# One trunk step: three sequence mixers, memory attention and feed-forward

A Trainium2 kernel in Tile, and a series of changes to it. Each change is traced through the code, then its result is given.

The kernel takes 1024 prompt tokens and 8 sample tokens through three mixers (gated linear attention, a gated recurrence and sliding-window attention), an output projection, attention over memory, and a feed-forward part. The 1032 columns are worked in three groups of 344, and dense products use activations and weights split into high and low `F32R` halves on `PE`. `ACT` evaluates table functions and copies, `DVE` and `POOL` do elementwise work, and DMA queues bring weight blocks into the `ws` slots, from which `halves` fills the `wh` and `wl` slots. Side work is written as generators that `pump` advances between dense matmuls, with `flag` keys and modelled slots deciding when each may continue. On the chip, semaphores derived from the tracked reads and writes of each tile order the engines.

## The inputs

The reference program's inputs, by name, type and shape:

~~~text
x_prompt: float32 [1, 1024, 1024]
x_sample: float32 [8, 1, 1024]
mem_prompt: float32 [1, 256, 1024]
state_gla: float32 [1, 8, 4, 48, 96]
state_rg_h: float32 [1, 8, 384]
state_rg_conv: float32 [1, 8, 3, 384]
cache_swa_k: float32 [1, 8, 128, 2, 64]
cache_swa_v: float32 [1, 8, 128, 2, 64]
cache_mem_k: float32 [1, 8, 256, 4, 64]
cache_mem_v: float32 [1, 8, 256, 4, 64]
g_mix: float32 [1, 1024]
w_in: float32 [1, 1024, 2448]
gla_w_gate2: float32 [1, 16, 192]
gla_b_gate: float32 [1, 192]
gla_g_out: float32 [1, 96]
rg_conv_w: float32 [1, 4, 384]
rg_conv_b: float32 [1, 384]
rg_w_a: float32 [1, 4, 96, 96]
rg_b_a: float32 [1, 384]
rg_w_x: float32 [1, 4, 96, 96]
rg_b_x: float32 [1, 384]
rg_lam: float32 [1, 384]
swa_g_q: float32 [1, 64]
swa_g_k: float32 [1, 64]
swa_sinks: float32 [1, 4]
w_out: float32 [1, 1024, 1024]
g_mem_x: float32 [1, 1024]
g_mem_m: float32 [1, 1024]
mem_w_q: float32 [1, 1024, 256]
mem_w_kv: float32 [1, 1024, 512]
mem_g_q: float32 [1, 64]
mem_g_k: float32 [1, 64]
mem_w_o: float32 [1, 256, 1024]
g_ffn: float32 [1, 1024]
ffn_w1: float32 [1, 1024, 4096]
ffn_w2: float32 [1, 4096, 1024]
~~~

## The kernel

This version passes the check below. Parts that the changes do not touch are left out, as marked.

~~~python
import math
from contextlib import ExitStack, contextmanager
import numpy as np
import concourse.bass as bass
import concourse.tile as tile
from concourse import mybir
from concourse._compat import with_exitstack
F32 = mybir.dt.float32
F32R = mybir.dt.float32r
U8 = mybir.dt.uint8
AF = mybir.ActivationFunctionType
ALU = mybir.AluOpType
AX = mybir.AxisListType
MUL, ADD, SUB, MAX, MIN = ALU.mult, ALU.add, ALU.subtract, ALU.max, ALU.min
ORDER = mybir.DependencyInfo(mybir.DependencyClass.NoSync, mybir.DependencyReason.SCHED_ONLY)
TABLES = {AF.Ln: "natural_log_exp_and_others", AF.Tanh: "exp_and_others"}
D = 1024
NP = 1024
NS = 8
N = NP + NS
GW = N // 3
G3 = 3 * GW
EPS = 1e-6
DFF = 4096
LEVELS = (64, 32, 16, 8, 4, 2, 1)
CHUNKS = (6, 6, 5, 5, 5, 5)
NSTAGE, NSPLIT = 3, 3
SLOTS = {"ws": (512, NSTAGE), "wh": (1024, NSPLIT), "wl": (1024, NSPLIT), "v": (3584, 1), "q": (2076, 5), "u": (1032, 2), "d": (2064, 2), "e": (2064, 2),
         "g": (1472, 1)}
BANKS = {"d": 2, "a": 1, "b": 2, "c": 2}
LIFT_W, LIFT_E = 300, 300
PACE = {"in": {"share": 0.85, "look": 1e9}, "mid": {"share": 1.1, "look": 1e9}, "mem": {"share": 0.85, "look": 1e9}}
CREDIT = 2000
RXF = -1
BIAS = {"ry_gen": 10000, "swa_tile": 10000}
PRIO = {"gla_out": 50, "rg_gen": -50, "ry_gen": -500, "sv_out": 100, "swa_stats": 200, "swa_tile": 1000}
@with_exitstack
def trunk_step(ctx: ExitStack, tc: tile.TileContext, I: dict, O: list, dbg=None):
    nc = tc.nc
    PE, ACT, DVE, POOL, SP = nc.tensor, nc.scalar, nc.vector, nc.gpsimd, nc.sync
    if dbg is not None and "trace" in dbg:
        PE, ACT, DVE, POOL, SP = (dbg["trace"](e) for e in (PE, ACT, DVE, POOL, SP))
    cst = ctx.enter_context(tc.tile_pool(name="cst", bufs=1))
    arena = ctx.enter_context(tc.tile_pool(name="arena", bufs=1))
    big = ctx.enter_context(tc.tile_pool(name="big", bufs=1))
    sml = ctx.enter_context(tc.tile_pool(name="sml", bufs=1))
    psd = ctx.enter_context(tc.tile_pool(name="psd", bufs=1, space=bass.MemoryType.PSUM))
    (y_prompt, y_sample, gla_sp, gla_ss, rgh_p, rgh_s, rgc_p, rgc_s,
     swk_p, swk_s, swv_p, swv_s, memk_p, memv_p) = O
    def note(t, tag, n):
        if dbg is not None and "tags" in dbg:
            dbg["tags"][getattr(t, "name", None) or t.tensor.name] = (tag, n)
        return t
    slots = {tag: [0.0] * SLOTS[tag][1] for tag in "vqudeg"}
    def T(tag, w, name, dt=F32):
        n = SLOTS[tag][1]
        if tag in slots and cur[0] is main:
            pump(lambda: slots[tag])
            assert slots[tag], (tag, name)
            slots[tag].remove(min(slots[tag]))
        return note(big.tile([128, SLOTS[tag][0]], dt, tag=tag, bufs=n, name=name), tag, n)[:, :w]
    def v3(ap, a):
        return ap.rearrange("p (a b) -> p a b", a=a)
    def sm(name, w, bufs=2, p=128, dt=F32):
        return note(sml.tile([p, w], dt, tag=name, bufs=bufs, name=name), name, bufs)
    def bank(tag, w, name):
        return note(psd.tile([128, w], F32, tag=tag, bufs=BANKS[tag], name=name), "ps_" + tag, BANKS[tag])
    def psD(name):
        return bank("d", 512, name)
    def psA(name):
        return bank("a", 1024, name)
    def psB(name):
        return bank("b", 512, name)
    def psC(name):
        return bank("c", 512, name)
    lifted = [0]
    @contextmanager
    def lift(n):
        tc.cur_priority -= n
        lifted[0] += n
        yield
        tc.cur_priority += n
        lifted[0] -= n
    clk = {"pe": 0.0, "act": 0.0, "dve": 0.0}
    class Stream:
        def __init__(self, g=None, t=0.0):
            self.g, self.t, self.need, self.wait = g, t, (), 0.0
            name = g.__name__ if g else ""
            self.bias, self.prio = BIAS.get(name, 0), PRIO.get(name, 0)
# ... lines 90 to 92 left out
    def spend(eng, ns):
        if eng == "pe":
            pace["credit"] += ns * pace["share"] if cur[0] is main else -ns
            pace["credit"] = min(pace["credit"], CREDIT)
        s = max(clk[eng], 0.0 if cur[0] is main and eng == "pe" else cur[0].t)
        clk[eng] = s + ns
        cur[0].t = s + ns + 60.0
    def size(ap):
        n = 1
        for s in ap.shape[1:]:
            n *= s
        return n
    def mm(out, lhsT, rhs, start=True, stop=True):
        PE.matmul(out, lhsT, rhs, start=start, stop=stop)
        n = size(rhs)
        spend("pe", n / 2.4 if rhs.dtype == F32R and n >= 256 else max(64.0, n * 4 / 2.4))
    def tr(out, in_):
        k = in_.shape[0]
        PE.transpose(out, in_, ident[:k, :k])
        spend("pe", max(64.0, k * 2 / 2.4))
    table = {"last": None, "func": None}
    def follow(ins):
        if table["last"] is not None:
            tc.add_manual_dep(ins, table["last"].name, ORDER, reason="table")
        table["last"] = ins
    def act(out, in_, func, **kw):
        spend("act", 190 + 0.72 * size(in_))
        if func not in (AF.Ln, AF.Tanh):
            return ACT.activation(out, in_, func, **kw)
        if func != table["func"]:
            follow(ACT.preload_act_table_set(TABLES[func]).ins)
            table["func"] = func
        ins = ACT.activation(out, in_, func, **kw)
        follow(ins.ins)
        return ins
    def tt(out, a, b, op):
        spend("dve", 62 + 1.04 * size(out))
        return DVE.tensor_tensor(out, a, b, op=op)
    def ts(out, a, s1, s2=None, op0=MUL, op1=None):
        spend("dve", 62 + 0.6 * size(out))
        if op1 is None:
            DVE.tensor_scalar(out, a, s1, None, op0=op0)
        else:
            DVE.tensor_scalar(out, a, s1, s2, op0=op0, op1=op1)
    def stt(out, a, s, b, op0, op1, **kw):
        spend("dve", 62 + 1.04 * size(out))
        DVE.scalar_tensor_tensor(out, a, s, b, op0=op0, op1=op1, **kw)
    def reduce_(out, in_, op):
        spend("dve", 62 + 1.04 * size(in_))
        DVE.tensor_reduce(out, in_, axis=AX.X, op=op)
    def copy(out, in_):
        spend("dve", 62 + 1.04 * size(out))
        DVE.tensor_copy(out, in_)
    def f32(ap):
        return ap.bitcast(F32)
    def f32r(ap):
        return ap.bitcast(F32R)
    def rsqrt_few(out, ss, scale, tmp):
        ts(tmp, ss, scale, EPS, MUL, ADD)
        e = mhalf[:out.shape[0], 0:1] if len(out.shape) == 2 else mhalf[:out.shape[0], 0:1, None]
        cur[0].t += 400 + 166 * size(out)
        POOL.tensor_tensor(out, tmp, e.to_broadcast(list(out.shape)), op=ALU.pow)
    def rsqrt(out, ss, scale, tmp):
        ts(tmp, ss, scale, EPS, MUL, ADD)
        act(out, tmp, AF.Ln)
        act(out, out, AF.Exp, scale=-0.5)
        stt(tmp, tmp, -0.5, out, MUL, MUL)
        tt(tmp, tmp, out, MUL)
        stt(out, tmp, 1.5, out, ADD, MUL)
    marks = {}
    def mark(key, ins):
        marks[key] = ins.ins
    def late(ins, key):
        tc.add_manual_dep(ins.ins, marks[key].name, ORDER, reason="late")
    done = {}
    streams = []
    def flag(key):
        done[key] = cur[0].t
    uses = {}
    def release(tag, key=None, n=1):
        uses[key] = uses.get(key, 0) + 1
        if key is None or uses[key] == n:
            slots[tag].append(cur[0].t)
    def ready(e):
# ... lines 177 to 187 left out
    def advance(e):
# ... lines 189 to 199 left out
        cur[0] = main
    def pump(until=None):
        while streams:
            best = None
            for e in streams:
                r = ready(e)
                if r is not None and (best is None or r + e.bias < best[0] + best[1].bias):
                    best = r, e
            if until is None and (best is None or pace["credit"] < 0 or best[0] > clk["pe"] + pace["look"]):
                break
            if until is not None and until():
                break
            clk["pe"] = max(clk["pe"], best[0])
            n, lifted[0] = lifted[0], 0
            tc.cur_priority += n
            with lift(best[1].prio):
                advance(best[1])
            tc.cur_priority -= n
            lifted[0] = n
    def drain():
        pump(lambda: False)
        assert not streams, [(e.g.__name__, [k for k in e.need if k not in done and not slots.get(k)]) for e in streams]
    def spawn(g):
        streams.append(Stream(g, clk["pe"]))
    def groups_of(t):
        return range(tok(t).start // GW, (tok(t).stop - 1) // GW + 1)
    def tiles_of(g):
        return [t for t in range(9) if g in groups_of(t)]
    def gs(g):
        return slice(g * GW, (g + 1) * GW)
    def tok(t):
        return slice(NS + t * 128, NS + t * 128 + 128) if t < 8 else slice(0, NS)
    ident = cst.tile([128, 128], F32, name="ident")
    ones = cst.tile([128, 128], F32, name="ones")
    bones = cst.tile([128, 128], F32, name="bones")
    mhalf = cst.tile([128, 1], F32, name="mhalf")
# ... lines 236 to 244 left out
    GMX, GMM, GFF, CW, CB, BA, BX, LAM, BG, GO, SGQ, SGK, MGQ, MGK = (
        0, 8, 16, 24, 36, 39, 42, 45, 48, 50, 53, 54, 55, 56)
    NR = 57
    PRM = cst.tile([128, NR], F32, name="PRM")
    def param_loads(pr):
        def pld(row, n, name):
            SP.dma_start(pr[row:row + n, :], I[name].rearrange("o (i p) -> (o i) p", p=128))
        def frag(row, c0, n, ap):
            SP.dma_start(pr[row:row + 1, c0:c0 + n], ap)
        SP.dma_start(pr[CW:CW + 12, :], I["rg_conv_w"].rearrange("o j (i p) -> (o j i) p", p=128))
# ... lines 255 to 273 left out
    XH = arena.tile([128, 8, N], F32R, name="XH")
    XL = arena.tile([128, 8, N], F32R, name="XL")
    XHf = f32(XH)
    stat = cst.tile([128, 12], F32, name="stat")
    rs1 = cst.tile([128, 12], F32, name="rs1")
    rtmp = cst.tile([128, 12], F32, name="rtmp")
    def halves(hi, lo, src):
        act(hi, src, AF.Copy)
        tt(lo, src, f32(hi), SUB)
    class Blk:
        def __init__(self, loads, nk, width=128, zero=()):
            self.loads, self.nk, self.width, self.zero = loads, nk, width, zero
            self.kh = 512 // width
            self.halves = -(-nk // self.kh)
            self.st, self.hi, self.lo = [], None, None
# ... lines 289 to 299 left out
        def split(self):
            if self.hi is None:
                self.hi = v3(T("wh", self.nk * self.width, "wh", F32R), self.nk)
                self.lo = v3(T("wl", self.nk * self.width, "wl", F32R), self.nk)
            ka, kb, st = self.st[self.cut]
            halves(self.hi[:, ka:kb], self.lo[:, ka:kb], st)
# ... lines 306 to 325 left out
    def drop(e):
        if e in order:
            order.remove(e)
            held["split"] -= isinstance(e, Blk)
            e.hi = e.lo = e.st = None
            feed()
    def wcols(name, spans, zero=(), nk=8, k0=0, width=128):
        w = I[name][0, 128 * k0:128 * (k0 + nk)].rearrange("(k p) c -> p k c", p=128)
        return Blk([(0, nk, (0, 128), (d, d + n), w[:, :, s:s + n]) for d, s, n in spans], nk, width, zero)
    def dense(ps, terms):
        n = len(terms)
        for i, (wh, wl, xh, xl) in enumerate(terms):
            mm(ps, wh, xh, start=(i == 0), stop=False)
            mm(ps, wh, xl, start=False, stop=False)
            mm(ps, wl, xh, start=False, stop=(i == n - 1))
            if cur[0] is main:
                pump()
    def x_terms(b, g):
        return [(b.hi[:, k], b.lo[:, k], XH[:, k, gs(g)], XL[:, k, gs(g)]) for k in range(8)]
    def win_q(ft):
        sp = [(0, 96 * ft, 48), (64, 96 * ft + 48, 48)] + ([(48, 768, 16)] if ft == 0 else [])
        return wcols("w_in", sp, [(112, 16)] + ([] if ft == 0 else [(48, 16)]))
    def win_k(ft):
        return wcols("w_in", [(0, 192 + 96 * ft, 48), (64, 240 + 96 * ft, 48)], [(48, 16), (112, 16)])
    def win_c(c0):
        return wcols("w_in", [(0, c0, 128)])
    def win_v(half, kk):
        sp = [(0, 384, 256)] if half == 0 else [(0, 640, 128), (128, 2320, 128)]
        return wcols("w_in", sp, nk=4, k0=4 * kk, width=256)
    def load_x(t, x, c=slice(0, D)):
        n = 128 if t < 8 else NS
        src = I["x_prompt"][0][t * 128:(t + 1) * 128, c] if t < 8 else I["x_sample"].rearrange("b o d -> (b o) d")[:, c]
        SP.dma_start(x[:n], src)
    def bcast_row(row, name):
        p = psA(name)
        for h in range(2):
            mm(p[:, 512 * h:512 * h + 512], ones[0:1, :], row[0:1, 512 * h:512 * h + 512])
        return p
    def xnorm(t, x, GB):
        n = 128 if t < 8 else NS
        j, xv = XL[:n, :, tok(min(t, 7))], v3(x[:n], 8)
        act(j, xv, AF.Square, accum_out=stat[:n, t:t + 1])
        rsqrt_few(rs1[:n, t:t + 1], stat[:n, t:t + 1], 1.0 / D, rtmp[:n, t:t + 1])
        stt(x[:n], x[:n], rs1[:n, t:t + 1], GB[:n], MUL, MUL)
    def xform(t, x):
        n = 128 if t < 8 else NS
        for h in range(2):
            p = psB("xtp")
            for k in range(4):
                tr(p[:, k * 128:k * 128 + n], x[:n, (4 * h + k) * 128:(4 * h + k + 1) * 128])
            halves(XH[:, 4 * h:4 * h + 4, tok(t)], XL[:, 4 * h:4 * h + 4, tok(t)], v3(p, 4)[:, :, :n])
    hb = cst.tile([128, 6], F32, name="hb")
    sp4 = cst.tile([128, 3], F32, name="sp4")
    nsp4 = cst.tile([128, 3], F32, name="nsp4")
    spt = cst.tile([128, 4, 3], F32, name="spt")
    qsc = cst.tile([128, 2], F32, name="qsc")
    gkq = cst.tile([128, 2], F32, name="gkq")
    gq8 = cst.tile([128, 2], F32, name="gq8")
    hgo = cst.tile([128, 3], F32, name="hgo")
    tiny = cst.tile([128, 1], F32, name="tiny")
# ... lines 386 to 389 left out
    def derive():
        ts(hb, PRM[:, BA:BA + 6], 0.5)
        ts(hgo, PRM[:, GO:GO + 3], 0.5)
        for c, q, k in ((0, SGQ, SGK), (1, MGQ, MGK)):
            ts(gq8[:, c:c + 1], PRM[:, q:q + 1], 0.125)
            tt(gkq[:, c:c + 1], gq8[:, c:c + 1], PRM[:, k:k + 1], MUL)
        lam = PRM[:, LAM:LAM + 3]
        e, z, z2, p = (spt[:, i] for i in range(4))
        act(e, lam, AF.Abs)
        act(e, e, AF.Exp, scale=-1.0)
        ts(z, e, 2.0, None, ADD)
        DVE.reciprocal(z, z)
        tt(z, z, e, MUL)
        tt(z2, z, z, MUL)
        DVE.memset(p, 0.0)
        for c in range(17, 1, -2):
            stt(p, p, 1.0 / c, z2, ADD, MUL)
        stt(p, p, 1.0, z, ADD, MUL)
        ts(e, lam, -4.0, 0.0, MUL, MAX)
        stt(sp4, p, 8.0, e, MUL, ADD)
        ts(nsp4, sp4, -1.0)
    GATES = ("rg_w_a", "rg_w_x")
    KEPT = {(0, 0): 0, (1, 1): 128, (2, 2): 256, (0, 1): 384, (2, 1): 448, (1, 2): 576, (1, 0): 608}
    WIDE = 736
    RX, RY, RGW = {}, {}, {}
    st_rg = cst.tile([128, 3, 32], F32, name="st_rg")
    def gate_weights():
        sv = RGW["w"] = T("g", 2 * WIDE, "gw")
        POOL.memset(sv, 0.0)
        for n, name in enumerate(GATES):
            for b in range(4):
                lo, hi = 96 * b, 96 * b + 96
                for i in range(lo // 128, (hi - 1) // 128 + 1):
                    r0, r1 = max(lo, 128 * i), min(hi, 128 * i + 128)
                    for j in range(lo // 128, (hi - 1) // 128 + 1):
                        c0, c1 = max(lo, 128 * j), min(hi, 128 * j + 128)
                        o = n * WIDE + KEPT[i, j] - 128 * j
                        POOL.dma_start(sv[r0 - 128 * i:r1 - 128 * i, o + c0:o + c1],
                                       I[name][0, b, r0 - lo:r1 - lo, c0 - lo:c1 - lo])
    def rg_state_load():
        r = EC[:32, 512:896]
        SP.dma_start(r[0:24, :], I["state_rg_conv"][0].rearrange("b j f -> (b j) f"))
        SP.dma_start(r[24:32, :], I["state_rg_h"][0])
    def rg_state():
        r = EC[:32, 512:896]
        p = psB("rgstp")
        for i in range(3):
            tr(p[:, i * 32:(i + 1) * 32], r[:, i * 128:(i + 1) * 128])
        act(st_rg.rearrange("p a b -> p (a b)"), p[:, :96], AF.Copy)
    def rx_evac(i, g, ps):
        if g not in RX:
            xy = T("q", 3 * (GW + 3) + G3, "xy")
            RX[g], RY[g] = v3(xy[:, :3 * (GW + 3)], 3), v3(xy[:, 3 * (GW + 3):], 3)
        if g == 0:
            POOL.memset(RX[0][:, i, NS:NS + 3], 0.0)
            act(RX[0][:, i, 0:NS], ps[:, 0:NS], AF.Copy)
            act(RX[0][:, i, NS + 3:], ps[:, NS:], AF.Copy)
# ... lines 447 to 451 left out
    def ry_evac(i, g, ps):
        act(RY[g][:, i], ps, AF.Copy)
        if i == 2:
            flag(("ry", g))
    def rg_gen(g):
# ... lines 457 to 472 left out
        xcf, R = xr[:, :G3], xr[:, G3:]
        xc = v3(xcf, 3)
        for i in range(3):
            for dst, src in [(xc[:, i, p0:], rx[:, i, p0 + 3:])] + ([] if g else [(xc[:, i, :NS], rx[:, i, :NS])]):
                act(dst, src, AF.Identity, scale=PRM[:, CW + 9 + i:CW + 10 + i], bias=PRM[:, CB + i:CB + i + 1])
        for i in range(3):
            for j in range(3):
                w = PRM[:, CW + 3 * j + i:CW + 3 * j + i + 1]
                stt(xc[:, i, p0:], rx[:, i, p0 + j:p0 + j + pn], w, xc[:, i, p0:], MUL, ADD)
                if g == 0:
                    stt(xc[:, i, :NS], st_rg[:, i, 0:24].rearrange("p (b j) -> p b j", j=3)[:, :, j], w,
                        xc[:, i, :NS], MUL, ADD)
        yield ["e"]
        tg = T("e", 2 * G3, "tg")
        A, TI = tg[:, :G3], tg[:, G3:]
        for n, dst, b0 in ((0, v3(A, 3), 0), (1, v3(TI, 3), 3)):
            for j in range(3):
                p = psB("rgp")[:, :GW]
                ks = ((0, 1), (0, 1, 2), (1, 2))[j]
                for i in ks:
                    o = n * WIDE + KEPT[i, j]
                    mm(p, RGW["w"][:, o:o + 128], xc[:, i], start=(i == ks[0]), stop=(i == ks[-1]))
                act(dst[:, j], p, AF.Tanh, scale=0.5, bias=hb[:, b0 + j:b0 + j + 1])
                yield
        if g == 2:
            release("g")
        for j in range(3):
            act(v3(R, 3)[:, j], v3(A, 3)[:, j], AF.Tanh, scale=sp4[:, j:j + 1], bias=sp4[:, j:j + 1])
        for j in range(3):
            act(v3(A, 3)[:, j], v3(A, 3)[:, j], AF.Exp, scale=nsp4[:, j:j + 1], bias=nsp4[:, j:j + 1])
        stt(xcf, TI, 1.0, xcf, ADD, MUL)
        yield
        act(TI, A, AF.Square)
        stt(R, TI, 1.0, R, ADD, MUL)
        act(R, R, AF.Ln, scale=0.25, bias=tiny[:, 0:1])
        act(R, R, AF.Exp, scale=0.5)
        tt(R, R, xcf, MUL)
        yield [("rx", min(g + 1, 2))] + ([("h", g - 1)] if g else [])
# ... lines 511 to 532 left out
        if g == 2:
            release("q", ("xy", 2), 2)
    def ry_gen(g):
        yield [("ry", g), "e"]
        y = RY[g].rearrange("p a b -> p (a b)")
# ... lines 538 to 550 left out
    W2P = cst.tile([64, 4, 64], F32, name="W2P")
    mk = cst.tile([128, 8, 64], U8, name="mk")
    GL = {}
    GS8 = cst.tile([128, 3, 16], F32, name="GS8")
    def gla_w2():
        POOL.memset(W2P, 0.0)
        SP.dma_start(W2P[48:64, :, 0:48], I["gla_w_gate2"][0].rearrange("r (a c) -> r a c", c=48))
# ... lines 558 to 570 left out
    def pair(name):
        return T("q", 2 * N, name).rearrange("p (i c) -> p i c", i=2)
    def q_evac(i, g, ps):
        if "q" not in GL:
            GL["q"] = pair("qT")
        act(GL["q"][:, i, gs(g)], ps, AF.Copy, scale=qsc[:, i:i + 1])
        flag(("q", i, g))
    def k_evac(i, g, ps):
        if "k" not in GL:
            GL["k"] = pair("kT")
        act(GL["k"][:, i, gs(g)], ps, AF.Copy)
        flag(("k", i, g))
# ... lines 583 to 615 left out
    V = {}
# ... lines 617 to 632 left out
    EL = cst.tile([128, 8, 2], F32, name="EL")
    LC = cst.tile([128, 8, 2], F32, name="LC")
    def gla_prep(t):
# ... lines 636 to 638 left out
        E = T("d", 2048, "E").rearrange("p (i l c) -> p i l c", i=2, l=8)
# ... lines 640 to 650 left out
        QE = E[:, :, 7]
# ... lines 652 to 672 left out
    SSQ = cst.tile([128, 9, 4], F32, name="SSQ")
    ORR = cst.tile([128, 9, 4], F32, name="ORR")
    OTM = cst.tile([128, 9, 4], F32, name="OTM")
    def o_evac(o, n, t, sq):
        of = o.rearrange("p a b -> p (a b)")
        act(sq[:n], of, AF.Square)
        reduce_(SSQ[:n, t], v3(sq[:n], 4), ADD)
        mark(("o", t), act(V[t][:n], of, AF.Copy))
        flag(("o", t))
    def gla_main():
        for t in range(8):
# ... lines 684 to 688 left out
            for half in range(2):
                X = psA("gx")
# ... lines 691 to 760 left out
    def gla_sample():
# ... lines 762 to 789 left out
        X = psA("sgx")
# ... lines 791 to 796 left out
        oT = sml.tile([96, 2, 16], F32, tag="soT", bufs=1, name="soT")
# ... lines 798 to 804 left out
    GG = {}
# ... lines 806 to 826 left out
    def pieces(t):
# ... lines 828 to 833 left out
        return out
    def gla_out(ts_):
        yield [("o", t) for t in ts_] + [("gog", g) for t in ts_ for g in groups_of(t)]
        n = 128 if ts_[0] < 8 else NS
# ... lines 838 to 859 left out
    SW = {}
    sinkb = cst.tile([128, 4], F32, name="sinkb")
    sink32 = cst.tile([32, 1], F32, name="sink32")
    DI = cst.tile([128, 256], F32, name="DI")
    NSL = cst.tile([128, 4], F32, name="NSL")
    for h in range(4):
        DVE.memset(NSL[:, h:h + 1], -(2.0 ** (-2 * (h + 1))))
    SRQ_ = cst.tile([128, 36], F32, name="SRQ")
    SRQ = SRQ_[:, :32]
    SSC = cst.tile([128, 32], F32, name="SSC")
    kout = cst.tile([128, 8], F32, name="kout")
    vnT = cst.tile([128, 8], F32, name="vnT")
# ... lines 872 to 881 left out
    def sq_evac(i, g, ps):
        if "q" not in SW:
            SW["q"] = pair("qS")
        act(SW["q"][:, i, gs(g)], ps, AF.Copy)
        flag(("sq", i, g))
    def sk_evac(i, g, ps):
        act(SW["ks"][:, gs(g)], ps, AF.Copy)
        flag(("skr", g))
    def sk_gen(g):
# ... lines 891 to 906 left out
        if g != 1:
# ... lines 908 to 913 left out
            else:
                tr(p[:, :128], ko[:, 256:384])
                act(ko[:, :128], p[:, :128], AF.Copy)
                SP.dma_start(swk_p[0, 0].rearrange("t n d -> t (n d)"), ko[:, :128])
        release("e")
    def sv_out():
        yield [("v", 8), ("v", 7)]
        p = psB("vnp")
        tr(p[:, :8], SW["v", 8][:8])
        act(vnT, p[:, :8], AF.Copy)
        flag("vnT")
        SP.dma_start(swv_p[0, 0].rearrange("t n d -> t (n d)"), SW["v", 7])
        SP.dma_start(swv_s[0, :, 127].rearrange("b n d -> b (n d)"), SW["v", 8][:8])
        release("q", "ks", 9)
    def swa_stats():
        yield [("sq", i, g) for i in range(2) for g in range(3)] + ["e"]
        sq = T("e", 2 * N, "sqq").rearrange("p (i c) -> p i c", i=2)
        act(sq[:, :, NS:], SW["q"][:, :, NS:], AF.Square)
        yield
        p = psB("sst")
        for t in range(8):
            for i in range(2):
                mm(p[:, 4 * t + i:4 * t + 4:2], sq[:, i, tok(t)], bsel)
        release("e")
        rsqrt(SRQ, p[:, :32], 1.0 / 64, OTM.rearrange("p a b -> p (a b)")[:, :32])
        ts(SSC, p[:, :32], 1.0 / 64, EPS, MUL, ADD)
        tt(SSC, SSC, SRQ, MUL)
        tt(v3(SSC, 8), v3(SSC, 8), NSL[:, None, :].to_broadcast([128, 8, 4]), MUL)
        flag("sst")
    def swa_tile(t):
        yield ["early", "sst", ("v", t), "e"] + [("sk", g) for g in groups_of(t)]
        c = tok(t)
        kb0 = 0 if t else 1
        nk = 256 - 128 * kb0
        qS, ks = SW["q"], SW["ks"]
        kc = slice(c.start - 128 + 128 * kb0, c.stop)
        rq, sc = SRQ[:, 4 * t:4 * t + 4], SSC[:, 4 * t:4 * t + 4]
        pu = T("e", 2048, "P")
        P, PT = v3(pu[:, :1024], 4), v3(pu[:, 1024:], 2)
        for n in range(2):
            X = psB("sx")
            for i in range(2):
                r = slice(64 * n, 64 * n + 64)
                mm(X[:, i * 256:i * 256 + nk], qS[r, i, c], ks[r, kc])
            for i in range(2):
                h = 2 * n + i
                stt(P[:, h, :nk], DI[:, 128 * kb0:], sc[:, h:h + 1], X[:, i * 256:i * 256 + nk], MUL, ADD)
        yield
        mx, nm, den, es = sm("smx", 4), sm("snm", 4), sm("sden", 4), sm("ses", 4)
        reduce_(mx, P[:, :, :nk], MAX)
        tt(mx, mx, rq, MUL)
        tt(mx, mx, sinkb, MAX)
        ts(nm, mx, -1.0)
        tt(es, sinkb, mx, SUB)
        for h in range(4):
            act(P[:, h, :nk], P[:, h, :nk], AF.Exp, scale=rq[:, h:h + 1], bias=nm[:, h:h + 1],
                accum_out=den[:, h:h + 1])
        act(es, es, AF.Exp)
        tt(den, den, es, ADD)
        DVE.reciprocal(den, den)
        for kb in range(kb0, 2):
            yield
            pp = psB("spt")
            for h in range(4):
                k0 = (kb - kb0) * 128
                tr(pp[:, h * 128:(h + 1) * 128], P[:, h, k0:k0 + 128])
            act(PT[:, kb], pp, AF.Copy)
        yield
        po = psB("spo")
        for h in range(4):
            n = h // 2
            for kb in range(kb0, 2):
                mm(po[:, h * 64:(h + 1) * 64], PT[:, kb, h * 128:(h + 1) * 128],
                   SW["v", t - 1 + kb][:, n * 64:(n + 1) * 64], start=(kb == kb0), stop=(kb == 1))
        ot = pu[:, :256]
        tt(ot.rearrange("p (g n d) -> p n g d", g=2, n=2), po[:, :256].rearrange("p (n g d) -> p n g d", n=2, g=2),
           den.rearrange("p (n g) -> p n g", n=2)[:, :, :, None].to_broadcast([128, 2, 2, 64]), MUL)
        yield
        pt = psB("sotp")
        for i in range(2):
            tr(pt[:, i * 128:(i + 1) * 128], ot[:, i * 128:(i + 1) * 128])
        mark(("swa", t), act(qS[:, :, c], v3(pt[:, :256], 2), AF.Copy))
        flag(("swa", t))
        release("e")
        release("q", "ks", 9)
    def swa_halves(g):
        yield [("swa", t) for t in tiles_of(g) if t < 8] + [("free", g)] + (["swas"] if g == 0 else [])
        halves(XH[:, 6:8, gs(g)], XL[:, 6:8, gs(g)], SW["q"][:, :, gs(g)])
        flag(("swa_h", g))
        release("q", "qS", 3)
    def sm_rows(R, nk, sink, extra=None):
        mx, nm, den, es = (sml.tile([32, 1], F32, tag=f"r{x}", bufs=1, name=f"r{x}") for x in ("mx", "nm", "den", "es"))
        reduce_(mx, R[:, :nk], MAX)
        if sink is not None:
            tt(mx, mx, sink, MAX)
        ts(nm, mx, -1.0)
        act(R[:, :nk], R[:, :nk], AF.Exp, bias=nm, accum_out=den)
        if sink is not None:
            tt(es, sink, mx, SUB)
            act(es, es, AF.Exp)
# ... lines 1014 to 1016 left out
    def swa_sample():
        yield [("sk", 0), ("sq", 0, 0), ("sq", 1, 0), "vnT", ("swa", 7), "e"]
        u = T("e", 2048, "kc")
        KC, KT = v3(u[:, :1024], 8), v3(u[:, 1024:2048], 8)
# ... lines 1021 to 1030 left out
        VC = KC
# ... lines 1032 to 1045 left out
        X = psA("wx")
# ... lines 1047 to 1088 left out
    MKV = cst.tile([128, 1024], F32, name="MKV")
    MV, MK = v3(MKV[:, :512], 2), v3(MKV[:, 512:], 2)
    mst = cst.tile([128, 6], F32, name="mst")
    MH, ML = {}, {}
# ... lines 1093 to 1117 left out
    MB = {}
# ... lines 1119 to 1163 left out
    MQ, MO = {}, {}
# ... lines 1165 to 1177 left out
    def mem_out(g):
        return XH[:, 6:8, gs(g)], XL[:, 6:8, gs(g)]
    def mem_tile(g, t):
# ... lines 1181 to 1185 left out
        n = min(128, GW - c0)
        c = slice(c0, c0 + n)
        rq = MRQ[:, g, 4 * t:4 * t + 4]
        pu = T("d", 2048, "P")
        P, PT = v3(pu[:, :1024], 4), v3(pu[:, 1024:], 2)
        mx, den, nm = sm("smx", 4), sm("sden", 4), sm("snm", 4)
        for rg in range(2):
            X = psB("mx")
            for i in range(2):
                r = slice(64 * rg, 64 * rg + 64)
                mm(X[:n, i * 256:i * 256 + 256], mq[r, i, c], MK[r, i])
            h2 = slice(2 * rg, 2 * rg + 2)
            reduce_(mx[:n, h2], v3(X[:n], 2), MAX)
            stt(nm[:n, h2], mx[:n, h2], -1.0, rq[:n, h2], MUL, MUL)
            for i in range(2):
                h = 2 * rg + i
                act(P[:n, h], X[:n, i * 256:(i + 1) * 256], AF.Exp, scale=rq[:n, h:h + 1],
                    bias=nm[:n, h:h + 1], accum_out=den[:n, h:h + 1])
        DVE.reciprocal(den[:n], den[:n])
        for kb in range(2):
            yield
            pp = psB("mpt")
            for h in range(4):
                tr(pp[:, h * 128:h * 128 + n], P[:n, h, kb * 128:(kb + 1) * 128])
            act(v3(PT[:, kb], 4)[:, :, :n], v3(pp, 4)[:, :, :n], AF.Copy)
        yield
        po = psC("mpo")
        for h in range(4):
            hd = 2 * (h % 2) + h // 2
            for kb in range(2):
                mm(po[:n, hd * 64:(hd + 1) * 64], PT[:, kb, h * 128:h * 128 + n],
                   MV[:, kb, hd * 64:(hd + 1) * 64], start=(kb == 0), stop=(kb == 1))
        ot = pu[:, :256]
        dv = den[:n].rearrange("p (r i) -> p i r", r=2)[:, :, :, None].to_broadcast([n, 2, 2, 64])
        tt(ot[:n].rearrange("p (i r d) -> p i r d", i=2, r=2),
           po[:n, :256].rearrange("p (i r d) -> p i r d", i=2, r=2), dv, MUL)
        yield
        pt = psC("motp")
        for i in range(2):
            tr(pt[:, i * 128:i * 128 + n], ot[:n, i * 128:(i + 1) * 128])
        halves(oh[:, :, c], ol[:, :, c], v3(pt[:, :256], 2)[:, :, :n])
        flag(("mt", n0))
        release("d")
        release("e" if g < 2 else "q", ("mq", g), 3 if g else 4)
    MRQ, MTM = v3(SRQ_, 3), OTM.rearrange("p a b -> p (a b)")[:, :12]
    def mem_sample():
        yield ["g"]
        G = T("g", 1280, "mss")
        ring = [G[:, :512], MO[0][:, 768:1280]]
        KT, s = G[:, 512:1024], G[:, 1024:1280]
        mq = MQ[0]
        qh, sq, t2, qb, sT = s[:, 0:16], s[:, 16:32], s[:, 32:48], s[:, 48:80], s[:, 80:144]
        cs = slice(0, NS)
        def load(name, b):
            SP.dma_start(v3(ring[b % 2], 2), I[name][0, b].rearrange("(j p) h d -> p j (h d)", p=128))
        for b in range(2):
            load("cache_mem_k", b)
        act(v3(sq, 2), mq[:, :, cs], AF.Square)
        yield
        pp = psA("us")
# ... lines 1246 to 1294 left out
    XT, NRM = {}, {}
    def norm_halves(m, g, gcol):
        x = XT[m][:, gs(g)]
        gc = PRM[:, gcol + m:gcol + m + 1]
        act(XH[:, m, gs(g)], x, AF.Copy, scale=gc)
        stt(XL[:, m, gs(g)], x, gc, XHf[:, m, gs(g)], MUL, SUB)
    def ring():
        NRM["i"] = i = (NRM.get("i", -1) + 1) % 3
        return NRM["s"][:, gs(i)]
    def norm_sum(m, g, acc):
        x = XT[m][:, gs(g)]
        if m == 0:
            act(acc[:, gs(g)], x, AF.Square)
        else:
            q = ring()
            act(q, x, AF.Square)
            tt(acc[:, gs(g)], acc[:, gs(g)], q, ADD)
    def norm_end(g, acc):
        p = psB("nrm")[:, :GW]
        mm(p, ones, acc[:, gs(g)])
        rsqrt(acc[:, gs(g)], p, 1.0 / D, ring())
    steps, phase = [], ["in"]
    def step(blks, fn):
        steps.append((blks, fn, phase[0]))
        order.extend(b for b in blks if b not in order)
    def run_steps():
        for i, (blks, fn, ph) in enumerate(steps):
            pace.update(PACE[ph])
            feed()
            fn(blks)
            for b in blks:
                if i + 1 == len(steps) or b not in steps[i + 1][0]:
                    drop(b)
        steps.clear()
    def win_cell(b, g, evac, i):
        ps = psD("win")[:, :GW]
        dense(ps, x_terms(b, g))
        with lift(LIFT_E):
            evac(i, g, ps)
    def by_block(evac, i):
        def fn(blks):
            for g in range(3):
                win_cell(blks[0], g, evac, i)
        return fn
# ... lines 1339 to 1349 left out
    X = []
# ... lines 1351 to 1354 left out
    MR = {}
# ... lines 1356 to 1358 left out
    for t in (0, 8, 1, 2, 3, 4, 5, 6, 7):
# ... lines 1360 to 1362 left out
        if t == 3:
            EC = T("q", 1920, "early")
# ... lines 1365 to 1369 left out
    GB = bcast_row(row, "gb")
    release("u")
    TILES = ((0, 8, 1, 2), (3, 4, 5), (6, 7))
# ... lines 1373 to 1401 left out
    def v_cells(blks):
        for t in (0, 1, 2, 3, 4, 5, 6, 7, 8):
            v_cell(1, t, blks)
    def ry_all(blks):
        for g in range(3):
            for i, b in enumerate(blks):
                win_cell(b, g, ry_evac, i)
            flag(("free", g))
# ... lines 1410 to 1444 left out
    for i in range(2):
        step([wcols("w_in", [(0, 1936 + 64 * i, 64), (64, 2064 + 64 * i, 64)])], by_block(sq_evac, i))
    for c0, evac in ((1168, rx_evac), (784, gog_evac))[::RXF]:
        for i in range(3):
            step([win_c(c0 + 128 * i)], by_block(evac, i))
    step([win_c(1552 + 128 * i) for i in range(3)], ry_all)
    run_steps()
    class XBlk:
        halves, cut = 2, 0
        def __init__(self, t):
            self.t, self.st = t, []
        def stage(self):
            self.st.append(T("ws", 512, "xr"))
            h = len(self.st) - 1
            load_x(self.t, self.st[h], slice(512 * h, 512 * h + 512))
    XTW = {}
    def residual(blks):
        b = blks[0]
        if b.t == 0:
            XTW["v"], XTW[4], XTW[6] = T("v", 3 * N, "XT012"), pair("XT45"), pair("XT67")
            XT[3] = T("u", N, "XT3")
            NRM["p"] = T("q", 2 * G3, "nrm")
            NRM["s"], NRM["m"] = NRM["p"][:, G3:], NRM["p"][:, :G3]
            for m in range(3):
                XT[m] = XTW["v"][:, m * N:(m + 1) * N]
            for m in range(4, 8):
                XT[m] = XTW[m // 2 * 2][:, m % 2]
        n = 128 if b.t < 8 else NS
        c = tok(b.t)
        for h in range(2):
            p = psB("xrp")
            for k in range(4):
                tr(p[:, k * 128:k * 128 + n], b.st[h][:n, k * 128:(k + 1) * 128])
            b.cut += 1
            held["staged"] -= 1
            feed()
            pv = v3(p, 4)[:, :, :n]
            if h == 0:
                act(v3(XTW["v"], 3)[:, :, c], pv[:, 0:3], AF.Copy)
                copy(XT[3][:, c], pv[:, 3])
            else:
                act(XTW[4][:, :, c], pv[:, 0:2], AF.Copy)
                copy(XTW[6][:, :, c], pv[:, 2:4])
    def wout_blk(m):
        w = I["w_out"][0]
        c = slice(128 * m, 128 * m + 128)
        loads = [(0, 6, (0, 128), (0, 128), w[0:768, c].rearrange("(k p) c -> p k c", p=128))]
        for n in range(2):
            loads.append((6, 8, (64 * n, 64 * n + 64), (0, 128),
                          w[768 + 128 * n:896 + 128 * n, c].rearrange("(i p) c -> p i c", p=64)))
        return Blk(loads, 8)
    def wout(m, g, b):
        if m == 0:
            pump(lambda: all((k, g) in done for k in ("rgo", "gla_h", "swa_h")))
        ps = psD("wo")[:, :GW]
        dense(ps, [(b.hi[:, k], b.lo[:, k], XH[:, k, gs(g)], XL[:, k, gs(g)]) for k in (6, 7, 0, 1, 2, 3, 4, 5)])
        with lift(LIFT_E):
            tt(XT[m][:, gs(g)], XT[m][:, gs(g)], ps, ADD)
            norm_sum(m, g, NRM["m"])
            if m == 7:
                for k in range(8):
                    norm_halves(k, g, GMX)
        if m == 7:
            norm_end(g, NRM["m"])
    def mem_q(g):
        def fn(blks):
            u = T("e" if g < 2 else "q", 1456 if g else 1968, "mq")
            MQ[g], MO[g] = v3(u[:, :2 * GW], 2), u[:, 2 * GW:]
            for i in range(2):
                ps = psD("wq")[:, :GW]
                dense(ps, x_terms(blks[i], g))
                with lift(LIFT_E):
                    tt(MQ[g][:, i], ps, NRM["m"][:, gs(g)], MUL)
            spawn(mem_stats(g))
            if g == 0:
                spawn(mem_sample())
            for t in range(3):
                spawn(mem_tile(g, t))
        return fn
    def wmo_blk(half):
        w = I["mem_w_o"][0, :, 512 * half:512 * half + 512].rearrange("(k p) c -> p k c", p=128)
        return Blk([(0, 2, (0, 128), (0, 512), w)], 2, 512)
    def o_cell(g, m, b):
        if m == 0:
            if g == 0:
                NRM["f"] = T("u", G3, "rbf")
            keys = [("mt", 3 * g + t) for t in range(3)] + (["mos"] if g == 0 else [])
            pump(lambda: all(k in done for k in keys))
        oh, ol = mem_out(g)
        ps = psD("wmo")[:, :GW]
        c = slice(128 * (m % 4), 128 * (m % 4) + 128)
        dense(ps, [(b.hi[:, k, c], b.lo[:, k, c], oh[:, k], ol[:, k]) for k in range(2)])
        with lift(LIFT_E):
            tt(XT[m][:, gs(g)], XT[m][:, gs(g)], ps, ADD)
            for k in {6: (), 7: (6, 7)}.get(m, (m,)):
                norm_halves(k, g, GFF)
            norm_sum(m, g, NRM["f"])
        if m == 7:
            norm_end(g, NRM["f"])
    FH, FL = {}, {}
# ... lines 1545 to 1571 left out
    def ffn_up(j):
        def fn(blks):
            for g in range(3):
                f1_cell(j, g, blks[0], g == 0)
        return fn
    def ffn_down(n, m, last):
        def fn(blks):
            b = blks[0]
            for g in range(3):
                ps = psD("f2")[:, :GW]
                dense(ps, [(b.hi[:, k], b.lo[:, k], FH[k][:, gs(g)], FL[k][:, gs(g)]) for k in range(n)])
                with lift(LIFT_E):
                    tt(XT[m][:, gs(g)], XT[m][:, gs(g)], ps, ADD)
            if m == 7:
                for j in range(n):
                    release("qeeddq"[j])
            if last:
                y_out(m)
        return fn
    def w1_blk(f):
        return wcols("ffn_w1", [(0, 128 * f, 128)])
    phase[0] = "mem"
    for t in TILES[0]:
        step([XBlk(t)], residual)
    for g in range(3):
        side = [wmo_blk(h) for h in range(2)]
        for m in range(8):
            if g < 2:
                step([wout_blk(m)], lambda blks, m=m, g=g: wout(m, g, blks[0]))
            else:
                step([wout_blk(m), side[m // 4]], lambda blks, m=m: (wout(m, 2, blks[0]), o_cell(0, m, blks[1])))
        if g < 2:
            for t in TILES[g + 1]:
                step([XBlk(t)], residual)
        step([wcols("mem_w_q", [(0, 128 * i, 128)]) for i in range(2)], mem_q(g))
    def early_up(g):
        def first(blks):
            for i in range(2):
                for m in range(2):
                    o_cell(g + 1, 2 * i + m, blks[0])
                f1_cell(i, g, blks[1 + i], g == 0)
                drop(blks[1 + i])
        def second(blks):
            for m in range(4, 8):
                o_cell(g + 1, m, blks[0])
            f1_cell(2, g, blks[1], g == 0)
        step([wmo_blk(0), w1_blk(0), w1_blk(1)], first)
        step([wmo_blk(1), w1_blk(2)], second)
    early_up(0)
    early_up(1)
    step([w1_blk(f) for f in range(3)], lambda blks: [f1_cell(f, 2, blks[f]) for f in range(3)])
    f0 = 0
    for n in CHUNKS:
# ... lines 1625 to 1632 left out
_INS = ['x_prompt', 'x_sample', 'mem_prompt', 'state_gla', 'state_rg_h', 'state_rg_conv', 'cache_swa_k', 'cache_swa_v',
# ... lines 1634 to 1636 left out
_OUTS = [(1, 1024, 1024), (8, 1, 1024), (1, 1, 4, 48, 96), (1, 8, 4, 48, 96), (1, 1, 384), (1, 8, 384),
         (1, 1, 3, 384), (1, 8, 3, 384), (1, 1, 128, 2, 64), (1, 8, 128, 2, 64), (1, 1, 128, 2, 64),
         (1, 8, 128, 2, 64), (1, 1, 256, 4, 64), (1, 1, 256, 4, 64)]
def kernel(**inputs):
# ... lines 1641 to 1644 left out
    for name in _INS:
        a = np.ascontiguousarray(inputs[name])
        arrays[f"in_{name}_dram"] = a
        args[name] = nc.dram_tensor(f"in_{name}_dram", a.shape, mybir.dt.from_np(a.dtype), kind="ExternalInput").ap()
    for i, shape in enumerate(_OUTS):
        outs.append(nc.dram_tensor(f"out_{i}_dram", shape, F32, kind="ExternalOutput").ap())
# ... lines 1651 to 1655 left out
~~~

## The check

Each version is built for the chip and then run in the instruction-level simulator with its race detector on. The run must end, and the outputs must be finite and agree with the reference within bounds. A version can fail by a data race (a PSUM bank conflict among them), a semaphore race, a deadlock, NaN or inf, wrong values, a read of memory that it has not written, or a refusal by the build. The simulator fills memory that was never written with NaN and refuses most reads of bytes that still belong to an earlier tile. Tile gives a tile its slot at its first write; tiles of one tag take their slots in the order in which the code first writes them, while other ready work may be reordered; a deadlock over slots is found when the kernel is built.

## Change 1, to the kernel above

~~~diff
--- before.py
+++ after.py
@@ -153,7 +153,8 @@
         cur[0].t += 400 + 166 * size(out)
         POOL.tensor_tensor(out, tmp, e.to_broadcast(list(out.shape)), op=ALU.pow)
     def rsqrt(out, ss, scale, tmp):
-        ts(tmp, ss, scale, EPS, MUL, ADD)
+        if ss is not None:
+            ts(tmp, ss, scale, EPS, MUL, ADD)
         act(out, tmp, AF.Ln)
         act(out, out, AF.Exp, scale=-0.5)
         stt(tmp, tmp, -0.5, out, MUL, MUL)
@@ -931,12 +932,22 @@
         act(sq[:, :, NS:], SW["q"][:, :, NS:], AF.Square)
         yield
         p = psB("sst")
-        for t in range(8):
+        for a in range(2):
             for i in range(2):
-                mm(p[:, 4 * t + i:4 * t + 4:2], sq[:, i, tok(t)], bsel)
+                r = 64 * a + 32 * i
+                mm(p[r:r + 32], bones[:, 48:80], sq[:, i, NS + 512 * a:NS + 512 * a + 512])
+        s = sq[:, 0, :512]
+        act(s, p, AF.Copy)
+        p = psB("sstt")
+        for t in range(4):
+            tr(p[:, t * 128:(t + 1) * 128], s[:, t * 128:(t + 1) * 128])
+        pv = p.rearrange("p (t a i n j) -> p a t n i j", t=4, a=2, i=2, n=2)[..., 0]
+        tmp = OTM.rearrange("p a b -> p (a b)")[:, :32]
+        for a in range(2):
+            ts(tmp[:, 16 * a:16 * a + 16].rearrange("p (t n i) -> p t n i", t=4, n=2), pv[:, a], 1.0 / 64, EPS, MUL, ADD)
         release("e")
-        rsqrt(SRQ, p[:, :32], 1.0 / 64, OTM.rearrange("p a b -> p (a b)")[:, :32])
-        ts(SSC, p[:, :32], 1.0 / 64, EPS, MUL, ADD)
+        copy(SSC, tmp)
+        rsqrt(SRQ, None, 1.0, tmp)
         tt(SSC, SSC, SRQ, MUL)
         tt(v3(SSC, 8), v3(SSC, 8), NSL[:, None, :].to_broadcast([128, 8, 4]), MUL)
         flag("sst")
@@ -971,6 +982,8 @@
         act(es, es, AF.Exp)
         tt(den, den, es, ADD)
         DVE.reciprocal(den, den)
+        for h in range(4):
+            ts(P[:, h, :nk], P[:, h, :nk], den[:, h:h + 1])
         for kb in range(kb0, 2):
             yield
             pp = psB("spt")
@@ -980,19 +993,11 @@
             act(PT[:, kb], pp, AF.Copy)
         yield
         po = psB("spo")
-        for h in range(4):
-            n = h // 2
-            for kb in range(kb0, 2):
-                mm(po[:, h * 64:(h + 1) * 64], PT[:, kb, h * 128:(h + 1) * 128],
-                   SW["v", t - 1 + kb][:, n * 64:(n + 1) * 64], start=(kb == kb0), stop=(kb == 1))
-        ot = pu[:, :256]
-        tt(ot.rearrange("p (g n d) -> p n g d", g=2, n=2), po[:, :256].rearrange("p (n g d) -> p n g d", n=2, g=2),
-           den.rearrange("p (n g) -> p n g", n=2)[:, :, :, None].to_broadcast([128, 2, 2, 64]), MUL)
-        yield
-        pt = psB("sotp")
-        for i in range(2):
-            tr(pt[:, i * 128:(i + 1) * 128], ot[:, i * 128:(i + 1) * 128])
-        mark(("swa", t), act(qS[:, :, c], v3(pt[:, :256], 2), AF.Copy))
+        for kb in range(kb0, 2):
+            for n in range(2):
+                mm(po[64 * n:64 * n + 64, :256], SW["v", t - 1 + kb][:, n * 64:(n + 1) * 64],
+                   PT[:, kb, n * 256:n * 256 + 256], start=(kb == kb0), stop=(kb == 1))
+        mark(("swa", t), act(qS[:, :, c], v3(po[:, :256], 2), AF.Copy))
         flag(("swa", t))
         release("e")
         release("q", "ks", 9)
@@ -1202,6 +1207,8 @@
                 act(P[:n, h], X[:n, i * 256:(i + 1) * 256], AF.Exp, scale=rq[:n, h:h + 1],
                     bias=nm[:n, h:h + 1], accum_out=den[:n, h:h + 1])
         DVE.reciprocal(den[:n], den[:n])
+        for h in range(4):
+            ts(P[:n, h], P[:n, h], den[:n, h:h + 1])
         for kb in range(2):
             yield
             pp = psB("mpt")
@@ -1210,20 +1217,13 @@
             act(v3(PT[:, kb], 4)[:, :, :n], v3(pp, 4)[:, :, :n], AF.Copy)
         yield
         po = psC("mpo")
-        for h in range(4):
-            hd = 2 * (h % 2) + h // 2
+        for i in range(2):
             for kb in range(2):
-                mm(po[:n, hd * 64:(hd + 1) * 64], PT[:, kb, h * 128:h * 128 + n],
-                   MV[:, kb, hd * 64:(hd + 1) * 64], start=(kb == 0), stop=(kb == 1))
-        ot = pu[:, :256]
-        dv = den[:n].rearrange("p (r i) -> p i r", r=2)[:, :, :, None].to_broadcast([n, 2, 2, 64])
-        tt(ot[:n].rearrange("p (i r d) -> p i r d", i=2, r=2),
-           po[:n, :256].rearrange("p (i r d) -> p i r d", i=2, r=2), dv, MUL)
-        yield
-        pt = psC("motp")
-        for i in range(2):
-            tr(pt[:, i * 128:i * 128 + n], ot[:n, i * 128:(i + 1) * 128])
-        halves(oh[:, :, c], ol[:, :, c], v3(pt[:, :256], 2)[:, :, :n])
+                for rg in range(2):
+                    h, hd = 2 * rg + i, 2 * i + rg
+                    mm(po[64 * rg:64 * rg + 64, i * 128:i * 128 + n], MV[:, kb, hd * 64:(hd + 1) * 64],
+                       PT[:, kb, h * 128:h * 128 + n], start=(kb == 0), stop=(kb == 1))
+        halves(oh[:, :, c], ol[:, :, c], v3(po[:, :256], 2)[:, :, :n])
         flag(("mt", n0))
         release("d")
         release("e" if g < 2 else "q", ("mq", g), 3 if g else 4)
@@ -1308,7 +1308,7 @@
         else:
             q = ring()
             act(q, x, AF.Square)
-            tt(acc[:, gs(g)], acc[:, gs(g)], q, ADD)
+            POOL.tensor_tensor(acc[:, gs(g)], acc[:, gs(g)], q, op=ADD)
     def norm_end(g, acc):
         p = psB("nrm")[:, :GW]
         mm(p, ones, acc[:, gs(g)])
~~~

The change computes `swa_stats` sums with wide matmuls and a transpose, scales `P` before value matmuls that write transposed outputs directly, and moves a `norm_sum` addition to `POOL`. Two things are to be checked: whether the sums reach `tmp` in the tile and head order of `SRQ` and `SSC`, and whether each `start` in `po` leaves every unfinished accumulation group's written-bits intact.

Each wide matmul writes 32 rows at `r = 64 * a + 32 * i`, and `bones[:, 48:80]` takes sixteen columns on each side of column 64. A row of `p` is therefore `64 * a + 32 * i + 16 * n + j`, and its 512 columns are four tiles. After the copy to `s` and the transposes, `pv` unfolds columns as `(t a i n j)` and keeps `j` 0. The `ts` stores at `16 * a + 4 * t + 2 * n + i`: four times the tile, plus `h = 2 * n + i`. `copy(SSC, tmp)` precedes `rsqrt`, which overwrites `tmp`. The order holds.

In both attention loops the open groups write partitions 0 to 63 and 64 to 127 of `po`. The Trainium skill (PSUM — Partial Sum Buffer) limits a start's clearing to its bank on the 32-partition quadrants it writes. In `mem_tile`, `i` 1 starts after both groups of `i` 0 have ended, and clearing bits keeps data. This holds.

In both loops `po` has the partitions and columns that the removed transposes gave. `P` is scaled once, since the later multiplications are gone, and the `POOL` addition touches only SBUF.

Verdict: it passes the check.

Result: the version passed the check.

## Change 2, to the kernel above

~~~diff
--- before.py
+++ after.py
@@ -1210,20 +1210,13 @@
             act(v3(PT[:, kb], 4)[:, :, :n], v3(pp, 4)[:, :, :n], AF.Copy)
         yield
         po = psC("mpo")
-        for h in range(4):
-            hd = 2 * (h % 2) + h // 2
+        for i in range(2):
             for kb in range(2):
-                mm(po[:n, hd * 64:(hd + 1) * 64], PT[:, kb, h * 128:h * 128 + n],
-                   MV[:, kb, hd * 64:(hd + 1) * 64], start=(kb == 0), stop=(kb == 1))
-        ot = pu[:, :256]
-        dv = den[:n].rearrange("p (r i) -> p i r", r=2)[:, :, :, None].to_broadcast([n, 2, 2, 64])
-        tt(ot[:n].rearrange("p (i r d) -> p i r d", i=2, r=2),
-           po[:n, :256].rearrange("p (i r d) -> p i r d", i=2, r=2), dv, MUL)
-        yield
-        pt = psC("motp")
-        for i in range(2):
-            tr(pt[:, i * 128:i * 128 + n], ot[:n, i * 128:(i + 1) * 128])
-        halves(oh[:, :, c], ol[:, :, c], v3(pt[:, :256], 2)[:, :, :n])
+                for rg in range(2):
+                    h, hd = 2 * rg + i, 2 * i + rg
+                    mm(po[64 * rg:64 * rg + 64, i * 128:i * 128 + n], MV[:, kb, hd * 64:(hd + 1) * 64],
+                       PT[:, kb, h * 128:h * 128 + n], start=(kb == 0), stop=(kb == 1))
+        halves(oh[:, :, c], ol[:, :, c], v3(po[:, :256], 2)[:, :, :n])
         flag(("mt", n0))
         release("d")
         release("e" if g < 2 else "q", ("mq", g), 3 if g else 4)
~~~

In `mem_tile`, the change makes the value matmuls write head outputs transposed into `po` and feeds `po` directly to `halves`, removing `ot`, `dv` and the last transposes. Two things are to be checked: whether the partitions and columns of `po` match the head and token layout of `oh` and `ol`, and whether the values reaching `halves` are divided by their softmax row sums.

The new matmul takes 64 columns of `MV` at `hd = 2 * i + rg` as stationary operand and head `h = 2 * rg + i` of `PT` as moving operand. It writes partitions `64 * rg` onward and columns `i * 128` to `i * 128 + n`. The removed path put head `hd` at columns `hd * 64` of `ot` and transposed 128 columns per `i`, which also gives partition `64 * rg + d` and column `i * 128` plus the token. `halves` reads `v3(po[:, :256], 2)[:, :, :n]`, so the layout of `oh` and `ol` holds.

`P` leaves the `AF.Exp` activation as raw exponentials, with their row sums in `den`. `DVE.reciprocal(den[:n], den[:n])` still runs, but the only use of its result was `dv` in the deleted `tt`. Neither the transposes, the copy into `PT`, the matmuls nor `halves` multiplies by `den`.

The values in `oh` and `ol` are therefore too large by a factor of each row's sum over 256 keys. `o_cell` feeds them to the memory projection and adds the product to `XT`, so the prompt output is wrong.

Verdict: it gives wrong values.

Result: the version gave wrong values.

~~~text
output 0 (1, 1024, 1024): relative error 1.294e-01 (under 2e-2 is asked for); farthest at (0, 539, 163): -8.563075065612793 for 15.971492767333984
output 1 (8, 1, 1024): relative error 1.371e-06 (under 2e-2 is asked for); farthest at (2, 0, 773): -35.205570220947266 for -35.20549011230469
output 2 (1, 1, 4, 48, 96): relative error 2.462e-06 (under 2e-2 is asked for); farthest at (0, 0, 0, 30, 83): -5.171416759490967 for -5.171464443206787
output 3 (1, 8, 4, 48, 96): relative error 6.976e-07 (under 2e-2 is asked for); farthest at (0, 2, 1, 28, 21): 6.718997001647949 for 6.718985080718994
output 4 (1, 1, 384): relative error 3.848e-06 (under 2e-2 is asked for); farthest at (0, 0, 199): 4.902134895324707 for 4.9021477699279785
[cut]
~~~

## Change 3, on top of change 1

~~~diff
--- before.py
+++ after.py
@@ -153,8 +153,7 @@
         cur[0].t += 400 + 166 * size(out)
         POOL.tensor_tensor(out, tmp, e.to_broadcast(list(out.shape)), op=ALU.pow)
     def rsqrt(out, ss, scale, tmp):
-        if ss is not None:
-            ts(tmp, ss, scale, EPS, MUL, ADD)
+        ts(tmp, ss, scale, EPS, MUL, ADD)
         act(out, tmp, AF.Ln)
         act(out, out, AF.Exp, scale=-0.5)
         stt(tmp, tmp, -0.5, out, MUL, MUL)
@@ -932,22 +931,12 @@
         act(sq[:, :, NS:], SW["q"][:, :, NS:], AF.Square)
         yield
         p = psB("sst")
-        for a in range(2):
+        for t in range(8):
             for i in range(2):
-                r = 64 * a + 32 * i
-                mm(p[r:r + 32], bones[:, 48:80], sq[:, i, NS + 512 * a:NS + 512 * a + 512])
-        s = sq[:, 0, :512]
-        act(s, p, AF.Copy)
-        p = psB("sstt")
-        for t in range(4):
-            tr(p[:, t * 128:(t + 1) * 128], s[:, t * 128:(t + 1) * 128])
-        pv = p.rearrange("p (t a i n j) -> p a t n i j", t=4, a=2, i=2, n=2)[..., 0]
-        tmp = OTM.rearrange("p a b -> p (a b)")[:, :32]
-        for a in range(2):
-            ts(tmp[:, 16 * a:16 * a + 16].rearrange("p (t n i) -> p t n i", t=4, n=2), pv[:, a], 1.0 / 64, EPS, MUL, ADD)
+                mm(p[:, 4 * t + i:4 * t + 4:2], sq[:, i, tok(t)], bsel)
         release("e")
-        copy(SSC, tmp)
-        rsqrt(SRQ, None, 1.0, tmp)
+        rsqrt(SRQ, p[:, :32], 1.0 / 64, OTM.rearrange("p a b -> p (a b)")[:, :32])
+        ts(SSC, p[:, :32], 1.0 / 64, EPS, MUL, ADD)
         tt(SSC, SSC, SRQ, MUL)
         tt(v3(SSC, 8), v3(SSC, 8), NSL[:, None, :].to_broadcast([128, 8, 4]), MUL)
         flag("sst")
~~~

The change returns `swa_stats` to sixteen small matmuls against `bsel`, with `SRQ` and `SSC` computed directly from `p`, and makes the first `ts` of `rsqrt` unconditional. Two things are to be checked: whether columns `4 * t + i:4 * t + 4:2` of `p` hold the head order that `swa_tile` reads, and whether `p` still holds its sums when the later `ts` fills `SSC`.

The slice `4 * t + i:4 * t + 4:2` names two columns, `4 * t + i` and `4 * t + i + 2`, so half `n` of pair `i` lands at `4 * t + 2 * n + i`. `swa_tile` takes `SRQ[:, 4 * t:4 * t + 4]` and `SSC` alike, and uses entry `h = 2 * n + i` with `qS[r, i, c]`, where `r` starts at partition `64 * n`. The stationary operand `sq[:, i, tok(t)]` puts that tile's 128 tokens on the output partitions. Eight tiles fill columns 0 to 31, and the order matches.

Each of the sixteen matmuls is a complete group. The Trainium skill (PSUM — Partial Sum Buffer) says that a start clears written-bits and not data, so earlier columns of `p` survive later ones. `rsqrt` reads `p[:, :32]` in its first `ts` and after that writes only `tmp` and `SRQ`. The `ts` for `SSC` is the last reader of `p`, so its bank slot is not handed on before it. The sums are intact.

Both printed callers of `rsqrt`, here and in `norm_end`, pass a real `ss`, so the unconditional `ts` has an input.

Verdict: it passes the check.

Result: the version passed the check.

## Change 4, to the kernel above

~~~diff
--- before.py
+++ after.py
@@ -26,14 +26,14 @@
 CHUNKS = (6, 6, 5, 5, 5, 5)
 NSTAGE, NSPLIT = 3, 3
 SLOTS = {"ws": (512, NSTAGE), "wh": (1024, NSPLIT), "wl": (1024, NSPLIT), "v": (3584, 1), "q": (2076, 5), "u": (1032, 2), "d": (2064, 2), "e": (2064, 2),
-         "g": (1472, 1)}
+         "g": (1408, 1)}
 BANKS = {"d": 2, "a": 1, "b": 2, "c": 2}
-LIFT_W, LIFT_E = 300, 300
-PACE = {"in": {"share": 0.85, "look": 1e9}, "mid": {"share": 1.1, "look": 1e9}, "mem": {"share": 0.85, "look": 1e9}}
+LIFT_W, LIFT_E = 300, 1000
+PACE = {"in": {"share": 0.85, "look": 1e4}, "mid": {"share": 0.85, "look": 1e4}, "mem": {"share": 0.85, "look": 1e4}}
 CREDIT = 2000
 RXF = -1
-BIAS = {"ry_gen": 10000, "swa_tile": 10000}
-PRIO = {"gla_out": 50, "rg_gen": -50, "ry_gen": -500, "sv_out": 100, "swa_stats": 200, "swa_tile": 1000}
+BIAS = {}
+PRIO = {}
 @with_exitstack
 def trunk_step(ctx: ExitStack, tc: tile.TileContext, I: dict, O: list, dbg=None):
     nc = tc.nc
@@ -408,13 +408,14 @@
         ts(e, lam, -4.0, 0.0, MUL, MAX)
         stt(sp4, p, 8.0, e, MUL, ADD)
         ts(nsp4, sp4, -1.0)
+    NZ = {0: (0, 1), 1: (0, 1, 2), 2: (1, 2)}
     GATES = ("rg_w_a", "rg_w_x")
-    KEPT = {(0, 0): 0, (1, 1): 128, (2, 2): 256, (0, 1): 384, (2, 1): 448, (1, 2): 576, (1, 0): 608}
-    WIDE = 736
+    SLOT = {(0, 0): 0, (1, 1): 1, (2, 2): 2, (0, 1): 3, (1, 0): 3, (1, 2): 4, (2, 1): 4}
+    ROWS = {(0, 1): slice(96, 128), (1, 0): slice(0, 64), (1, 2): slice(64, 128), (2, 1): slice(0, 32)}
     RX, RY, RGW = {}, {}, {}
     st_rg = cst.tile([128, 3, 32], F32, name="st_rg")
     def gate_weights():
-        sv = RGW["w"] = T("g", 2 * WIDE, "gw")
+        sv = RGW["w"] = v3(T("g", 1280, "gw"), 10)
         POOL.memset(sv, 0.0)
         for n, name in enumerate(GATES):
             for b in range(4):
@@ -423,8 +424,7 @@
                     r0, r1 = max(lo, 128 * i), min(hi, 128 * i + 128)
                     for j in range(lo // 128, (hi - 1) // 128 + 1):
                         c0, c1 = max(lo, 128 * j), min(hi, 128 * j + 128)
-                        o = n * WIDE + KEPT[i, j] - 128 * j
-                        POOL.dma_start(sv[r0 - 128 * i:r1 - 128 * i, o + c0:o + c1],
+                        POOL.dma_start(sv[r0 - 128 * i:r1 - 128 * i, 5 * n + SLOT[i, j], c0 - 128 * j:c1 - 128 * j],
                                        I[name][0, b, r0 - lo:r1 - lo, c0 - lo:c1 - lo])
     def rg_state_load():
         r = EC[:32, 512:896]
@@ -488,10 +488,9 @@
         for n, dst, b0 in ((0, v3(A, 3), 0), (1, v3(TI, 3), 3)):
             for j in range(3):
                 p = psB("rgp")[:, :GW]
-                ks = ((0, 1), (0, 1, 2), (1, 2))[j]
-                for i in ks:
-                    o = n * WIDE + KEPT[i, j]
-                    mm(p, RGW["w"][:, o:o + 128], xc[:, i], start=(i == ks[0]), stop=(i == ks[-1]))
+                for q, i in enumerate(NZ[j]):
+                    r = ROWS.get((i, j), slice(0, 128))
+                    mm(p, RGW["w"][r, 5 * n + SLOT[i, j]], xc[r, i], start=(q == 0), stop=(q == len(NZ[j]) - 1))
                 act(dst[:, j], p, AF.Tanh, scale=0.5, bias=hb[:, b0 + j:b0 + j + 1])
                 yield
         if g == 2:
@@ -1461,6 +1460,8 @@
     def residual(blks):
         b = blks[0]
         if b.t == 0:
+            pump(lambda: all(k in done for k in [("gla_h", g) for g in range(3)] + [("swa_h", g) for g in range(3)] +
+                             [("rgo", 0)]))
             XTW["v"], XTW[4], XTW[6] = T("v", 3 * N, "XT012"), pair("XT45"), pair("XT67")
             XT[3] = T("u", N, "XT3")
             NRM["p"] = T("q", 2 * G3, "nrm")
@@ -1495,7 +1496,7 @@
         return Blk(loads, 8)
     def wout(m, g, b):
         if m == 0:
-            pump(lambda: all((k, g) in done for k in ("rgo", "gla_h", "swa_h")))
+            pump(lambda: ("rgo", g) in done)
         ps = psD("wo")[:, :GW]
         dense(ps, [(b.hi[:, k], b.lo[:, k], XH[:, k, gs(g)], XL[:, k, gs(g)]) for k in (6, 7, 0, 1, 2, 3, 4, 5)])
         with lift(LIFT_E):
@@ -1591,18 +1592,15 @@
     def w1_blk(f):
         return wcols("ffn_w1", [(0, 128 * f, 128)])
     phase[0] = "mem"
-    for t in TILES[0]:
-        step([XBlk(t)], residual)
     for g in range(3):
+        for t in TILES[g]:
+            step([XBlk(t)], residual)
         side = [wmo_blk(h) for h in range(2)]
         for m in range(8):
             if g < 2:
                 step([wout_blk(m)], lambda blks, m=m, g=g: wout(m, g, blks[0]))
             else:
                 step([wout_blk(m), side[m // 4]], lambda blks, m=m: (wout(m, 2, blks[0]), o_cell(0, m, blks[1])))
-        if g < 2:
-            for t in TILES[g + 1]:
-                step([XBlk(t)], residual)
         step([wcols("mem_w_q", [(0, 128 * i, 128)]) for i in range(2)], mem_q(g))
     def early_up(g):
         def first(blks):
~~~

The change packs off-diagonal gate blocks into shared slots read through `ROWS`, shrinks `g`, resets pacing and priorities, and reorders `residual` steps behind a new `pump`. Two things are to be checked: whether `ROWS` selects every nonzero row of each block and none of its slot partner's, and whether the streams that `pump` awaits can finish, with slots granted in an order that avoids deadlock.

Gate blocks are 96 wide, so block 1 spans 96 to 191 and block 2 spans 192 to 287. Piece `(0, 1)` occupies rows 96 to 127, `(1, 0)` rows 0 to 63, `(1, 2)` rows 64 to 127 and `(2, 1)` rows 0 to 31. `ROWS` names exactly these, and the partners in slots 3 and 4 share no row. The selection holds.

`pump` chooses which generator is advanced, but `rg_gen` has no `yield` inside its loop over `NZ[j]`. No order that `pump` picks separates that loop's matmuls, so no order of the awaited streams removes the fault below.

What decides is `j` 1. Its loop sends three matmuls into one bank `p`: `i` 0 with operands on partitions 96 to 127, `i` 1 on all 128, and `i` 2 on partitions 0 to 31. The first and third are different 32-row tiles of the array, each writing 344 columns on all four quadrants. The Trainium skill (PSUM — Partial Sum Buffer) says that different row tiles may not write one bank at once and that software must order them. The `act` reads `p` only afterwards, and the matmul between is no wait, so the two writes race.

Verdict: it fails with a data race.

Result: the version failed with a data race.

~~~text
PsumBankConflict: PSUM bank conflict (core 0): PE WRITE(rgp_4024) and the earlier PE WRITE(rgp_4024) both use PSUM bank 2, partitions 0-31, and nothing orders them: the earlier instruction is PE instruction #2311 and engine PE is only synchronized with PE instructions through #2307. PSUM collision: two Tensor Engine matmuls from different row tiles (stationary operands at SBUF partitions 96 and 0, tiling mode 32x128) write the same PSUM bank quadrant (partitions 0-127 and 0-127) without ordering. The PE array runs different row tiles of one tiling mode concurrently; on trn2 this is NRT error 1004 (PSUM_COLLISION) at 4 or more fp32 columns per matmul and silently wrong sums at 1-2 columns. Order the two with a semaphore wait, or put them on different banks. (neuron-cc's scheduler fences such pairs, in a pass concourse does not run; Tile serializes the accesses to each PSUM bank.)
[cut]
~~~
